# Hybrid layer: memory attention, mLSTM, forgetting attention, gated merge and feed-forward

A Trainium2 kernel in raw Bass, and a series of changes to it. Each change is traced through the code, then its result is given.

The kernel walks nine phases of matmul jobs, each cut into units of two K tiles whose weights pass through a ring of four slots. The sync engine loads raw weights, the scalar engine rounds them to a high part, and the tensor engine accumulates three high/low products into two alternating bank pairs of `acc`. The vector engine evacuates each job in `finish_job` and counts it on `acc_read`. While one group is projected, the attention steps of the group before run at fixed units through `att`, ordered by `step_pe`, `step_dve`, `step_act` and `y_done`. From `merge` on, finished tiles are transposed through `att` banks 0 and 1 under `tile_turned`, `tile_hi` and `tile_lo`.

## The inputs

The reference program's inputs, by name, type and shape:

~~~text
x: float32 [1, 256, 2048]
mem: float32 [1, 256, 2048]
norm_mix: float32 [1, 2048]
w_in: float32 [1, 2048, 14352]
b_in: float32 [1, 14352]
conv_w: float32 [1, 4, 2048]
conv_b: float32 [1, 2048]
mlstm_norm: float32 [1, 1024]
norm_mem: float32 [1, 2048]
w_mem_kv: float32 [1, 2048, 2048]
w_br_fox: float32 [1, 1024, 2048]
w_br_mlstm: float32 [1, 1024, 2048]
w_br_mem: float32 [1, 1024, 2048]
w_out: float32 [1, 2048, 2048]
norm_ffn: float32 [1, 2048]
w_ffn_in: float32 [1, 2048, 11264]
w_ffn_out: float32 [1, 5632, 2048]
norm_final: float32 [2048]
~~~

## The kernel

This version passes the check below. Parts that the changes do not touch are left out, as marked.

~~~python
from contextlib import ExitStack
import concourse.bass as bass
from concourse import mybir
F32 = mybir.dt.float32
F32R = mybir.dt.float32r
ALU = mybir.AluOpType
ACT = mybir.ActivationFunctionType
AX_X = mybir.AxisListType.X
P = 128
SEQ = 256
TT = SEQ // P
D = 2048
KD = D // P
NCOL = 512
UK = 2
NT = D // NCOL
EPS = 1e-6
MEM_LEN = 256
FOX_H, FOX_D = 8, 128
ML_H, ML_D = 4, 256
MEM_H, MEM_D = 4, 256
W = 1024
KW = W // P
D_FF = -(-8 * D // (3 * 256)) * 256
FT = D_FF // NCOL
FT_A = (FT + 1) // 2
RING = 4
LEAD = RING - 1
GROUPS = 4
GC = W // GROUPS
FOX_Q, FOX_F = 0, 3 * W
ML_Q = FOX_F + FOX_H
ML_V = ML_Q + 2 * W
ML_I = ML_Q + 3 * W
ML_O = ML_I + 2 * ML_H
MEM_Q = ML_O + W
GATES = MEM_Q + W
SMALL = FOX_H + 2 * ML_H
class Job:
    def __init__(self, lhs, kts, width, loads=1):
        self.lhs, self.kts, self.width, self.loads = lhs, kts, width, loads
        self.units = kts // UK
class Phase:
    def __init__(self, name, jobs, iters):
        self.name, self.jobs, self.iters = name, jobs, iters
        self.units = [(j, k) for j, job in enumerate(jobs) for k in range(job.units)]
def phases():
    out = [
        Phase("mem", [Job("mem", KD, NCOL, 2), Job("u", KD, GC)], GROUPS),
        Phase("ml", [Job("u", KD, NCOL, 2), Job("u", KD, NCOL, 2)], GROUPS),
        Phase("fox", [Job("u", KD, NCOL, 2), Job("u", KD, GC)], GROUPS),
        Phase("merge", [Job("u", KD, NCOL, 2), Job("y_mem", KW, NCOL), Job("u", KD, NCOL),
                        Job("y_ml", KW, NCOL), Job("u", KD, NCOL), Job("y_fox", KW, NCOL)], NT),
        Phase("out", [Job("merged", KD, NCOL, 2)] + [Job("merged", KD, NCOL)] * (NT - 1), 1),
        Phase("ffn_a", [Job("u", KD, NCOL), Job("u", KD, NCOL)], FT_A),
        Phase("down_a", [Job("hidden", FT_A * NCOL // P, NCOL)] * NT, 1),
        Phase("ffn_b", [Job("u", KD, NCOL), Job("u", KD, NCOL)], FT - FT_A),
        Phase("down_b", [Job("hidden", (FT - FT_A) * NCOL // P, NCOL)] * NT, 1),
    ]
    unit = job = 0
    loads = [0] * RING
    for p in out:
        p.unit0, p.job0, p.loads0 = unit, job, list(loads)
        p.per_slot = [sum(p.jobs[j].loads for j, _ in p.units[s::RING]) for s in range(RING)]
        loads = [a + b * p.iters for a, b in zip(loads, p.per_slot)]
        unit += len(p.units) * p.iters
        job += len(p.jobs) * p.iters
        assert len(p.units) % RING == 0 and len(p.jobs) % 2 == 0
    for p, q in zip(out, out[1:]):
        assert p.iters == 1 or p.jobs[0].loads == q.jobs[0].loads
    return out, unit
PHASES, UNITS = phases()
PHASE = {p.name: p for p in PHASES}
LINKS = {"mem": 2, "ml": 8, "fox": 5, "merge": 6, "ffn_a": 0, "ffn_b": 0}
class Chain:
    def __init__(self, engine, sem, links):
        self.engine, self.sem, self.links, self.n, self.turn = engine, sem, links, 0, None
    def link(self, instruction):
        instruction.then_inc(self.sem, 1)
        self.n += 1
        value = self.n if self.turn is None else self.turn + self.n
        self.engine.wait_ge(self.sem, value)
    def enter(self, i, first, phase):
        self.per = self.links[phase]
        self.turn, self.at = (i - first) * self.per, self.n
    def leave(self, turns):
        assert self.n - self.at == self.per, (self.n - self.at, self.per)
        self.n, self.turn = self.at + self.per * turns, None
def peeled(i):
    return isinstance(i, int)
def run_phases(engine, iteration, chain=None):
    for prev, phase in zip([None] + PHASES, PHASES):
        iteration(phase, 0, prev)
# ... lines 94 to 100 left out
def hybrid_layer(nc, x, mem, norm_mix, w_in, b_in, conv_w, conv_b, mlstm_norm, norm_mem, w_mem_kv,
# ... lines 102 to 104 left out
    def at(name, shape, dt, offset):
        return nc.alloc_sbuf_tensor_at(name, shape, dt, offset=offset)
# ... lines 107 to 114 left out
    with ctx:
        def sem(name):
            return ctx.enter_context(nc.semaphore(name))
# ... lines 118 to 130 left out
        KB = 1024
# ... lines 132 to 179 left out
        V_MIX, V_MEM, V_FFN, V_CB, V_CW = 0, KD, 2 * KD, 3 * KD, 4 * KD
        ssq = sb("ssq", [P, 4, TT, NT])
        rstd = sb("rstd", [P, 4, TT])
        stat = sb("stat", [P, 4, 4])
        acc = ctx.enter_context(nc.psum_tensor("acc", [P, 4, NCOL], F32))
        att = ctx.enter_context(nc.psum_tensor("att", [P, 4, NCOL], F32))
        raw_full = [sem(f"raw_full{s}") for s in range(RING)]
        hi_done, split_done, unit_used = sem("hi_done"), sem("split_done"), sem("unit_used")
        acc_read = sem("acc_read")
        bias_full = [sem("bias_full0"), sem("bias_full1")]
        consts, vecs_in, vecs_turned, vecs_done = sem("consts"), sem("vecs_in"), sem("vecs_turned"), sem("vecs_done")
        mem_here, x_here, small_here, small_bias_here, res_here, final_here = (
            sem("mem_here"), sem("x_here"), sem("small_here"), sem("small_bias_here"), sem("res_here"), sem("final_here"))
        start_turned, start_hi, start_lo = sem("start_turned"), sem("start_hi"), sem("start_lo")
        squared, mean_sq, rooted, rstd_done = sem("squared"), sem("mean_sq"), sem("rooted"), sem("rstd_done")
        small_hi_done, small_split, small_mm, small_act, small_dve, small_pe = (
            sem("small_hi_done"), sem("small_split"), sem("small_mm"), sem("small_act"), sem("small_dve"),
            sem("small_pe"))
        step_pe = {b: sem(f"{b}_step_pe") for b in ("mem", "ml", "fox")}
        step_dve = {b: sem(f"{b}_step_dve") for b in ("mem", "ml", "fox")}
        step_act = {b: sem(f"{b}_step_act") for b in ("mem", "ml", "fox")}
        y_hi = {b: sem(f"{b}_y_hi") for b in ("mem", "ml", "fox")}
        y_done = {b: sem(f"{b}_y_done") for b in ("mem", "ml", "fox")}
        gate_done = sem("gate_done")
# ... lines 204 to 207 left out
        PE_STEPS = {"mem": 4, "ml": 4, "fox": 5}
        DVE_STEPS = {"mem": 4, "ml": 6, "fox": 5}
        ACT_STEPS = {"mem": 3, "ml": 7, "fox": 4}
        TILE0 = {"merge": 0, "out": NT, "ffn_a": 2 * NT, "ffn_b": 2 * NT + FT_A}
        def iteration_units(phase, i):
            for u, (j, k) in enumerate(phase.units):
                yield i * len(phase.units) + (phase.unit0 + u), u % RING, u, j, phase.jobs[j], k
        def job_number(phase, i, j):
            return i * len(phase.jobs) + (phase.job0 + j)
        def pair(w, first, step, i, rows):
            v = w[:, first:first + 2 * step].rearrange("(k p) (g c) -> p k g c", p=P, g=2)
            return v[:, rows, :, bass.ds(i * GC, GC)]
        def flat(w, cols, rows):
            return w.rearrange("(k p) c -> p k c", p=P)[:, rows, cols]
        def source(phase, i, j, k):
            rows = slice(k * UK, (k + 1) * UK)
            if phase.name == "mem":
                return pair(w_mem_kv[0], 0, W, i, rows) if j == 0 else \
                    flat(w_in[0], bass.ds(i * GC + MEM_Q, GC), rows)
            if phase.name == "ml":
                return pair(w_in[0], ML_Q, W, i, rows) if j == 0 else pair(w_in[0], ML_V, ML_O - ML_V, i, rows)
            if phase.name == "fox":
                return pair(w_in[0], FOX_Q, W, i, rows) if j == 0 else \
                    flat(w_in[0], bass.ds(i * GC + 2 * W, GC), rows)
            if phase.name == "merge":
                b = 2 - j // 2
                if j % 2 == 0:
                    return flat(w_in[0], bass.ds(i * NCOL + (GATES + b * D), NCOL), rows)
                return flat((w_br_fox, w_br_mlstm, w_br_mem)[b][0], bass.ds((i - 1) * NCOL + NCOL, NCOL), rows)
            if phase.name == "out":
                return flat(w_out[0], slice(j * NCOL, (j + 1) * NCOL), rows)
            tile0 = 0 if phase.name.endswith("a") else FT_A
            if phase.name.startswith("ffn"):
                return flat(w_ffn_in[0], bass.ds(i * NCOL + (tile0 * NCOL + j * D_FF), NCOL), rows)
            kt0 = tile0 * NCOL // P
            rows = slice(kt0 + k * UK, kt0 + (k + 1) * UK)
            return flat(w_ffn_out[0], slice(j * NCOL, (j + 1) * NCOL), rows)
        def bias_of(phase, j):
            if phase.name == "mem":
                return (1, 0, 1) if j == 1 else None
            if phase.name in ("ml", "fox"):
                return (j, 0, 1)
            if phase.name == "merge" and j % 2 == 0:
                return ((j // 2) % 2, j // 4, 2 - (j // 2) % 2)
            return None
        BIAS0 = {"mem": (0, 0), "ml": (0, GROUPS), "fox": (GROUPS, 2 * GROUPS), "merge": (2 * GROUPS, 3 * GROUPS)}
        def bias_number(phase, i, j):
            slot, k, per = bias_of(phase, j)
            return slot, i * per + (BIAS0[phase.name][slot] + k)
        def bias_source(phase, i, j):
            b = b_in[0]
            if phase.name == "mem":
                v = b[bass.ds(i * GC + MEM_Q, GC)]
            elif phase.name == "merge":
                v = b[bass.ds(i * NCOL + (GATES + (2 - j // 2) * D), NCOL)]
            elif phase.name == "fox" and j == 1:
                v = b[bass.ds(i * GC + 2 * W, GC)]
            else:
                first, step = ((FOX_Q, W) if phase.name == "fox" else (ML_Q, W) if j == 0 else (ML_V, ML_O - ML_V))
                v = b[first:first + 2 * step].rearrange("(g c) -> g c", g=2)[:, bass.ds(i * GC, GC)]
            return v.partition_broadcast(P)
        @block.sync
        def _(sp):
            def iteration(phase, i, prev):
                for n, slot, u, j, job, k in iteration_units(phase, i):
                    if k == 0 and bias_of(phase, j):
                        bslot, number = bias_number(phase, i, j)
                        if not (peeled(i) and phase.unit0 == 0):
                            sp.wait_ge(acc_read, job_number(phase, i, j) - 1)
                        sp.dma_start(bias[:, bslot, 0:job.width] if job.width != NCOL or phase.name == "merge" else
                                     bias[:, bslot, :].rearrange("p (g c) -> p g c", g=2),
                                     bias_source(phase, i, j)).then_inc(bias_full[bslot], 16)
                    if not (peeled(i) and phase.unit0 == 0 and u < RING):
                        sp.wait_ge(split_done, n - (RING - 1))
                    src = source(phase, i, j, k)
                    if job.loads == 1:
                        sp.dma_start(w_raw[:, slot, :, 0:job.width], src).then_inc(raw_full[slot], 16)
                    else:
                        for g in range(2):
                            half = src[:, :, g, :] if len(src.shape) == 4 else src[:, :, g * GC:(g + 1) * GC]
                            sp.dma_start(w_raw[:, slot, :, g * GC:(g + 1) * GC], half).then_inc(raw_full[slot], 16)
                    if phase.name == "out" and u == 2 * LEAD:
                        sp.wait_ge(unit_used, PHASE["out"].unit0)
                        sp.dma_start(res[:], x[0].rearrange("(t p) c -> p t c", p=P)).then_inc(res_here, 16)
                        sp.dma_start(g_final[:], norm_final.partition_broadcast(P)).then_inc(final_here, 16)
            run_phases(sp, iteration)
            for n in range(NT):
                for t in range(TT):
                    sp.wait_ge(final_done, n * TT + t + 1)
                    sp.dma_start(out[0, t * P:(t + 1) * P, n * NCOL:(n + 1) * NCOL],
                                 res[:, t, n * NCOL:(n + 1) * NCOL]).then_inc(stored, 16)
            sp.wait_ge(stored, 16 * NT * TT)
        @block.gpsimd
        def _(pool):
# ... lines 302 to 318 left out
        def _(pe):
            def turn(dst, src):
                return pe.matmul(dst, src, ident[0:src.shape[0], 0:src.shape[0]], is_transpose=True)
            def start_group(g):
                if g == 0:
                    pe.wait_ge(mem_here, 16)
                if g == KD // 2:
                    pe.wait_ge(x_here, 16)
                if g >= 4:
                    pe.wait_ge(start_lo, g - 3)
# ... lines 329 to 355 left out
                    turn(att[:, 3, t * ML_H:(t + 1) * ML_H], a_ml[:, t * P:(t + 1) * P])
                for t in range(TT):
                    last = turn(att[:, 2, t * ML_H:(t + 1) * ML_H], fm_ml[:, t * P:(t + 1) * P])
                last.then_inc(small_pe, 1)
            def mem_turn_qk(a):
                pe.wait_ge(acc_read, a * 2 + (PHASE["mem"].job0 + 2))
                pe.wait_ge(y_done["mem"], a * 1)
                for d in range(2):
                    for t in range(TT):
                        turn(att[:, 0, d * SEQ + t * P:d * SEQ + (t + 1) * P], buf_b[:, t, 0, d * P:(d + 1) * P])
                        last = turn(att[:, 1, d * SEQ + t * P:d * SEQ + (t + 1) * P],
                                    buf_a[:, t, d * P:(d + 1) * P])
                last.then_inc(step_pe["mem"], 1)
            def mem_scores(a):
                pe.wait_ge(step_dve["mem"], a * DVE_STEPS["mem"] + 1)
                pe.wait_ge(step_act["mem"], a * ACT_STEPS["mem"] + 1)
# ... lines 372 to 376 left out
                last.then_inc(step_pe["mem"], 1)
            def mem_turn_p(a):
                pe.wait_ge(step_dve["mem"], a * DVE_STEPS["mem"] + 3)
                for m in range(2):
# ... lines 381 to 383 left out
                last.then_inc(step_pe["mem"], 1)
            def mem_values(a):
                pe.wait_ge(step_dve["mem"], a * DVE_STEPS["mem"] + 4)
                for e in range(2):
# ... lines 388 to 391 left out
                last.then_inc(step_pe["mem"], 1)
            def ml_turn_qk(a):
                pe.wait_ge(acc_read, a * 2 + (PHASE["ml"].job0 + 2))
                for g in range(4):
                    for t in range(TT):
                        last = turn(att[:, g // 2, (g % 2) * SEQ + t * P:(g % 2) * SEQ + (t + 1) * P],
                                    buf_a[:, t, g * P:(g + 1) * P])
                last.then_inc(step_pe["ml"], 1)
            def ml_scores(a):
                pe.wait_ge(step_dve["ml"], a * DVE_STEPS["ml"] + 2)
                pe.wait_ge(y_done["ml"], a * 1)
                for s, cols, ts in ((0, slice(0, SEQ), slice(0, SEQ)), (1, slice(SEQ, SEQ + P), slice(P, SEQ))):
                    for d in range(2):
                        pe.matmul(att[:, 2, cols], buf_t[:, 2 + d, s * P:(s + 1) * P], buf_t[:, d, ts],
                                  start=(d == 0), stop=(d == 1))
                last = pe.matmul(att[:, 3, 0:SEQ], plus_one[:], buf_f[0:ML_H, 0, :], start=True, stop=True)
                last.then_inc(step_pe["ml"], 1)
            def ml_values(a):
                pe.wait_ge(step_dve["ml"], a * DVE_STEPS["ml"] + 4)
                p_t = buf_p[:, 2:4, :].rearrange("p a b -> p (a b)")
# ... lines 412 to 415 left out
                last.then_inc(step_pe["ml"], 1)
            def ml_turn_y(a):
                pe.wait_ge(step_dve["ml"], a * DVE_STEPS["ml"] + 6)
                for e in range(2):
# ... lines 420 to 422 left out
                last.then_inc(step_pe["ml"], 1)
            def fox_turn_qk(a):
                pe.wait_ge(acc_read, a * 2 + (PHASE["fox"].job0 + 2))
                for h in range(2):
                    for g in range(2):
                        for t in range(TT):
                            last = turn(att[:, h, g * SEQ + t * P:g * SEQ + (t + 1) * P],
                                        buf_a[:, t, g * GC + h * P:g * GC + (h + 1) * P])
                last.then_inc(step_pe["fox"], 1)
            def fox_scores(a):
                pe.wait_ge(step_dve["fox"], a * DVE_STEPS["fox"] + 2)
                pe.wait_ge(step_act["fox"], a * ACT_STEPS["fox"] + 1)
                pe.wait_ge(y_done["fox"], a * 1)
                for h in range(2):
                    for t, cols, n in ((0, slice(0, P), P), (1, slice(P, P + SEQ), SEQ)):
                        pe.matmul(att[:, 2 + h, cols], buf_x[:, 2 * h, t * P:(t + 1) * P],
                                  buf_x[:, 2 * h + 1, 0:n], start=True, stop=False)
                        last = pe.matmul(att[:, 2 + h, cols], minus_one[:], buf_f[:, h, 0:n],
                                         start=False, stop=True)
                    last.then_inc(step_pe["fox"], 1)
            def fox_turn_p(a):
                pe.wait_ge(step_dve["fox"], a * DVE_STEPS["fox"] + 4)
                for h in range(2):
# ... lines 446 to 448 left out
                last.then_inc(step_pe["fox"], 1)
            def fox_values(a):
                pe.wait_ge(step_dve["fox"], a * DVE_STEPS["fox"] + 5)
                pe.wait_ge(step_act["fox"], a * ACT_STEPS["fox"] + 4)
# ... lines 453 to 455 left out
                              p_t[:, 0:SEQ], start=True, stop=False)
                    last = pe.matmul(att[:, 2, h * SEQ + P:(h + 1) * SEQ], buf_b[:, 1, 0, h * P:(h + 1) * P],
                                     p_t[:, SEQ:SEQ + P], start=False, stop=True)
                last.then_inc(step_pe["fox"], 1)
            def turn_tile(src, q, jobs):
                pe.wait_ge(acc_read, jobs)
                pe.wait_ge(tile_lo, q * 2)
                for b in range(2):
                    for k in range(2):
                        for t in range(TT):
                            last = turn(att[:, b, k * SEQ + t * P:k * SEQ + (t + 1) * P],
                                        src[:, t, (2 * b + k) * P:(2 * b + k + 1) * P])
                    last.then_inc(tile_turned, 1)
            ATTENTION = {"mem": {0: mem_turn_qk, 2: mem_scores, 4: mem_turn_p, 6: mem_values},
                         "ml": {0: ml_turn_qk, 5: ml_scores, 8: ml_values, 12: ml_turn_y},
                         "fox": {0: fox_turn_qk, 3: fox_scores, 7: fox_turn_p, 10: fox_values}}
            def after_unit(phase, i, prev, u):
                if prev is None:
                    if 4 + u < KD:
                        start_group(4 + u)
                elif prev.name in ATTENTION:
                    if u in ATTENTION[prev.name]:
                        ATTENTION[prev.name][u](GROUPS - 1 if peeled(i) else i - 1)
                if phase.name == "ml" and prev.name == "mem":
                    for at_unit, do in ((8, small_products), (10, small_turn), (12, small_back)):
                        if u == at_unit:
                            do()
                    if u == 15:
                        pe.wait_ge(y_done["mem"], GROUPS)
                        pe.wait_ge(small_dve, 4)
                        pe.wait_ge(small_act, 3)
                if phase.name == "fox" and prev.name == "ml" and u == 15:
                    pe.wait_ge(y_done["ml"], GROUPS)
                if phase.name == "merge" and prev.name == "merge" and u == 1:
                    turn_tile(merged, i - 1, job_number(phase, i, 0))
                if phase.name == "out" and u % (KD // UK) == 1:
                    j = u // (KD // UK)
                    if j == 0:
                        turn_tile(merged, NT - 1, job_number(phase, i, 0))
                    else:
                        turn_tile(res[:, :, (j - 1) * NCOL:j * NCOL], NT + j - 1, job_number(phase, i, j))
                if phase.name == "ffn_a" and u == 1:
                    if prev.name == "out":
                        turn_tile(res[:, :, (NT - 1) * NCOL:NT * NCOL], 2 * NT - 1, job_number(phase, i, 0))
                    else:
                        turn_tile(buf_a, i + (TILE0["ffn_a"] - 1), job_number(phase, i, 0))
                if phase.name == "ffn_b" and u == 1 and prev.name == "ffn_b":
                    turn_tile(buf_a, i + (TILE0["ffn_b"] - 1), job_number(phase, i, 0))
                if phase.name in ("down_a", "down_b") and u == 1:
                    turn_tile(buf_a, TILE0["ffn_b"] - 1 if phase.name == "down_a" else TILE0["ffn_b"] + FT - FT_A - 1,
                              job_number(phase, i, 0))
            def ready_operand(phase, i, prev, j, k):
                if prev is None:
                    pe.wait_ge(start_lo, (KD // UK) * j + k + 1)
                if phase.name == "merge" and prev.name == "fox" and j == 5 and k == 0:
                    pe.wait_ge(y_done["fox"], GROUPS)
                if phase.name == "merge" and prev.name == "fox" and j == 1 and k == 0:
                    pe.wait_ge(y_done["mem"], GROUPS)
                    pe.wait_ge(y_done["ml"], GROUPS)
                per_tile = NCOL // P // UK
                if phase.name == "out" and j == 0 and k in (0, (NT - 1) * per_tile):
                    pe.wait_ge(tile_lo, 2 * (NT - 1 if k == 0 else NT))
                if phase.name == "ffn_a" and prev.name == "out" and j == 0 and k in (0, (NT - 1) * per_tile):
                    pe.wait_ge(tile_lo, 2 * (2 * NT - 1 if k == 0 else 2 * NT))
                if phase.name in ("down_a", "down_b") and j == 0:
                    tiles = phase.jobs[0].kts * P // NCOL
                    done = TILE0["ffn_a"] + (FT_A if phase.name == "down_a" else FT)
                    if k in (0, (tiles - 1) * per_tile):
                        pe.wait_ge(tile_lo, 2 * (done - 1 if k == 0 else done))
            def iteration(phase, i, prev):
                for n, slot, u, j, job, k in iteration_units(phase, i):
                    if k == 0 and prev is not None:
                        pe.wait_ge(acc_read, job_number(phase, i, j) - 1)
                    ready_operand(phase, i, prev, j, k)
                    pe.wait_ge(split_done, n + 1)
                    hi, lo = lhs[job.lhs]
                    for kk in range(UK):
                        kt = k * UK + kk
                        for t in range(TT):
                            for a, b in ((hi, w_hi), (hi, w_lo), (lo, w_hi)):
                                last = pe.matmul(acc[:, 2 * (j % 2) + t, 0:job.width],
                                                 a[:, kt, t * P:(t + 1) * P], b[:, slot, kk, 0:job.width],
                                                 start=(kt == 0 and a is hi and b is w_hi),
                                                 stop=(kt == job.kts - 1 and a is lo))
                    last.then_inc(unit_used, 1)
                    after_unit(phase, i, prev, u)
            pe.wait_ge(consts, 1)
            pe.wait_ge(vecs_in, 96)
            turn(att[:, 3, 0:P], vec_rows[:])
            turn(att[:, 3, P:P + KW], ml_rows[:]).then_inc(vecs_turned, 1)
            for g in range(3):
                start_group(g)
            pe.wait_ge(vecs_done, 1)
            start_group(3)
            run_phases(pe, iteration)
        @block.scalar
        def _(act):
            def round_unit(n, slot, number, width, first):
                act.wait_ge(raw_full[slot], number * 16)
                if not first:
                    act.wait_ge(unit_used, n - (RING - 1))
                act.activation(w_hi[:, slot, :, 0:width], w_raw[:, slot, :, 0:width], ACT.Copy).then_inc(hi_done, 1)
# ... lines 558 to 576 left out
            def small_round():
                act.wait_ge(small_here, 32)
                act.activation(small_hi[:], small_raw[:], ACT.Copy).then_inc(small_hi_done, 1)
            def small_log():
# ... lines 581 to 649 left out
            def fox_y(a):
                act.wait_ge(step_pe["fox"], a * 5 + 5)
                act.activation(y["fox"][0][:, bass.ds(a * 2, 2), :], att[:, 2, :].rearrange("p (e t) -> p e t", e=2),
                               ACT.Copy).then_inc(y_hi["fox"], 1)
            def tile_hi_part(dst, kt0, q, gain=None):
                for b in range(2):
                    act.wait_ge(tile_turned, q * 2 + b + 1)
# ... lines 657 to 665 left out
            def square_tile(which, n, ready):
                act.wait_ge(ready[0], ready[1])
                for t in range(TT):
                    act.activation(scratch[:], res[:, t, n * NCOL:(n + 1) * NCOL], ACT.Square,
                                   accum_out=ssq[:, which, t, n:n + 1]).then_inc(squared, 1)
                    if not (n == NT - 1 and t == TT - 1 and which == 3):
                        act.wait_ge(squared, (which * TT if which < 2 else 2 * TT + (which - 2) * TT * NT) + n * TT + t + 1)
            ATTENTION = {"mem": {0: mem_k, 2: mem_exp, 6: mem_y},
                         "ml": {0: ml_pad, 2: ml_sigmoids, 5: ml_exp, 9: ml_square, 12: ml_y},
                         "fox": {0: fox_qk, 3: fox_exp, 7: fox_p, 10: fox_y}}
            def after_unit(phase, i, prev, u, n):
                last_of_job = u + 1 == len(phase.units) or phase.units[u + 1][1] == 0
                if prev is None:
                    if 4 + u < KD:
                        start_group(4 + u)
                    if u == 5:
                        square_start(0)
                    if u == 6:
                        root(0)
                    if u == 12:
                        square_start(1)
                    if u == 13:
                        root(1)
                elif prev.name in ATTENTION:
                    if u in ATTENTION[prev.name]:
                        ATTENTION[prev.name][u](GROUPS - 1 if peeled(i) else i - 1)
                if phase.name == "ml" and prev.name == "mem":
                    for at_unit, do in ((6, small_round), (9, small_log), (12, small_floor)):
                        if u == at_unit:
                            do()
                if phase.name == "merge":
                    if u == 1 and prev.name == "merge":
                        tile_hi_part(merged_hi, (i - 1) * 4, i - 1)
                    if last_of_job and phase.units[u][0] % 2 == 0:
                        j = phase.units[u][0] // 2
                        act.wait_ge(acc_read, job_number(phase, i, 2 * j) + 1)
                        act.activation(gate[:], gate[:], ACT.Sigmoid).then_inc(gate_done, 1)
                if phase.name == "out":
                    j = u // (KD // UK)
                    if u % (KD // UK) == 1:
                        if j == 0:
                            tile_hi_part(merged_hi, (NT - 1) * 4, NT - 1)
                        else:
                            tile_hi_part(u_hi, (j - 1) * 4, NT + j - 1, V_FFN)
                    if last_of_job:
                        square_tile(2, j, (acc_read, job_number(phase, i, j) + 1))
                if phase.name in ("ffn_a", "ffn_b"):
                    if u == 1:
                        if prev.name == "out":
                            tile_hi_part(u_hi, (NT - 1) * 4, 2 * NT - 1, V_FFN)
                        elif prev is phase:
                            tile_hi_part(h_hi, (i - 1) * 4, i + (TILE0[phase.name] - 1))
                    if prev.name == "out" and u == 3:
                        root(2)
                    if last_of_job and phase.units[u][0] == 0:
                        act.wait_ge(unit_used, n + 1)
                        act.wait_ge(rstd_done, 3)
                        for t in range(TT):
                            act.activation(gate[:, t, :], acc[:, t, :], ACT.Sigmoid,
                                           scale=rstd[:, 2, t:t + 1]).then_inc(ffn_sig, 1)
                if phase.name in ("down_a", "down_b"):
                    if u == 1:
                        tiles = FT_A if phase.name == "down_a" else FT - FT_A
                        q = TILE0["ffn_a"] + (FT_A if phase.name == "down_a" else FT) - 1
                        tile_hi_part(h_hi, (tiles - 1) * 4, q)
                    if last_of_job and phase.name == "down_b":
                        j = phase.units[u][0]
                        square_tile(3, j, (acc_read, job_number(phase, i, j) + 1))
# ... lines 734 to 752 left out
            def iteration(phase, i, prev):
                for n, slot, u, j, job, k in iteration_units(phase, i):
                    ahead(phase, i, u)
                    after_unit(phase, i, prev, u, n)
            act.dma_start(mem_in[:], mem[0].rearrange("(t p) c -> p t c", p=P)).then_inc(mem_here, 16)
            rows = lambda v: v.rearrange("(r c) -> r c", c=P)
            act.dma_start(ml_rows[:], rows(mlstm_norm[0])).then_inc(vecs_in, 16)
            for r0, v in ((V_MIX, norm_mix[0]), (V_MEM, norm_mem[0]), (V_FFN, norm_ffn[0]), (V_CB, conv_b[0])):
                act.dma_start(vec_rows[r0:r0 + KD, :], rows(v)).then_inc(vecs_in, 16)
            act.dma_start(vec_rows[V_CW:V_CW + 4 * KD, :],
                          conv_w[0].rearrange("j (r c) -> (j r) c", c=P)).then_inc(vecs_in, 16)
            act.dma_start(x_in[:], x[0].rearrange("(t p) c -> p t c", p=P)).then_inc(x_here, 16)
            small_w = w_in[0].rearrange("(k p) c -> p k c", p=P)
            act.dma_start(small_raw[:, :, 0:FOX_H], small_w[:, :, FOX_F:FOX_F + FOX_H]).then_inc(small_here, 16)
            act.dma_start(small_raw[:, :, FOX_H:SMALL], small_w[:, :, ML_I:ML_I + 2 * ML_H]).then_inc(small_here, 16)
            act.dma_start(small_bias[:, 0:FOX_H], b_in[0, FOX_F:FOX_F + FOX_H].partition_broadcast(P)
                          ).then_inc(small_bias_here, 16)
            act.dma_start(small_bias[:, FOX_H:SMALL], b_in[0, ML_I:ML_I + 2 * ML_H].partition_broadcast(P)
                          ).then_inc(small_bias_here, 16)
            for u in range(LEAD):
                round_unit(u, u, PHASES[0].jobs[0].loads, NCOL, True)
            act.wait_ge(vecs_done, 1)
            for g in range(4):
                start_group(g)
            run_phases(act, iteration)
            root(3)
        @block.vector
        def _(dve):
# ... lines 781 to 809 left out
            def small_remainder():
                dve.wait_ge(small_hi_done, 1)
                dve.tensor_tensor(small_lo[:], small_raw[:], small_hi[:].bitcast(F32), ALU.subtract
                                  ).then_inc(small_split, 1)
            def small_logits():
                dve.wait_ge(small_mm, 1)
                dve.wait_ge(small_bias_here, 32)
                for t in range(TT):
                    last = dve.scalar_tensor_tensor(z[:, t, :], att[:, 3, t * SMALL:(t + 1) * SMALL],
                                                    rstd[:, 1, t:t + 1], small_bias[:], ALU.mult, ALU.add)
                link(last)
                dve.scalar_tensor_tensor(z_abs[:], z[:], -1.0, z[:], ALU.mult, ALU.max).then_inc(small_dve, 1)
            def small_log_sigmoid():
# ... lines 823 to 837 left out
            def y_lo(b, a):
                dve.wait_ge(y_hi[b], a + 1)
                bank = 1 if b == "mem" else 2
                dve.tensor_tensor(y[b][1][:, bass.ds(a * 2, 2), :], att[:, bank, :].rearrange("p (e t) -> p e t", e=2),
                                  y[b][0][:, bass.ds(a * 2, 2), :].bitcast(F32), ALU.subtract
                                  ).then_inc(y_done[b], 1)
            def mem_q(a):
                dve.wait_ge(step_pe["mem"], a * 4 + 1)
                dve.tensor_scalar(buf_x[:, 0:2, 0:SEQ], att[:, 0, :].rearrange("p (d t) -> p d t", d=2),
                                  MEM_D ** -0.5, None, ALU.mult).then_inc(step_dve["mem"], 1)
            def mem_max(a):
                dve.wait_ge(step_pe["mem"], a * 4 + 2)
# ... lines 850 to 862 left out
            def mem_y(a):
                y_lo("mem", a)
# ... lines 865 to 920 left out
            def ml_y(a):
                dve.wait_ge(y_hi["ml"], a + 1)
                for e in range(2):
                    last = dve.scalar_tensor_tensor(
# ... lines 925 to 927 left out
                        ALU.mult, ALU.subtract)
                last.then_inc(y_done["ml"], 1)
            def fox_qk(a):
                for h in range(2):
# ... lines 932 to 960 left out
            def fox_y(a):
                y_lo("fox", a)
            def tile_lo_part(hi, lo, kt0, q, gain=None):
                for b in range(2):
                    dve.wait_ge(tile_hi, q * 2 + b + 1)
# ... lines 966 to 969 left out
                    else:
                        for k in range(2):
                            kt = kt0 + 2 * b + k
                            last = dve.scalar_tensor_tensor(lo[:, kt, :], att[:, b, k * SEQ:(k + 1) * SEQ],
                                                            vec[:, gain + kt:gain + kt + 1],
                                                            hi[:, kt, :].bitcast(F32), ALU.mult, ALU.subtract)
                    last.then_inc(tile_lo, 1)
            ATTENTION = {"mem": {0: mem_q, 2: mem_max, 4: mem_p, 6: mem_y},
                         "ml": {0: ml_conv_1, 1: ml_conv_2, 3: ml_silu, 5: ml_weights, 8: ml_denominator,
                                9: ml_output, 12: ml_y},
                         "fox": {0: fox_qk, 3: fox_max, 7: fox_p, 10: fox_y}}
            def finish_job(phase, i, prev, j, n):
                job = phase.jobs[j]
                bank = 2 * (j % 2)
                number = job_number(phase, i, j)
                dve.wait_ge(unit_used, n + 1)
                if not (peeled(i) and phase.job0 == 0 and j == 0):
                    dve.wait_ge(acc_read, number)
                b = bias_of(phase, j)
                if b:
                    slot, load = bias_number(phase, i, j)
                    dve.wait_ge(bias_full[slot], load * 16 + 16)
                if phase.name in ATTENTION:
                    if prev is not None:
                        a = GROUPS - 1 if peeled(i) else i - 1
                        steps = {"mem": (4, 1), "ml": (1, 3), "fox": (1, 5)}[prev.name][j]
                        dve.wait_ge(step_pe[prev.name], a * PE_STEPS[prev.name] + steps)
# ... lines 997 to 1012 left out
                elif phase.name == "merge":
                    dve.wait_ge(gate_done, i * 3 + (j // 2 + 1))
                    if j == 1 and not peeled(i):
                        dve.wait_ge(tile_turned, i * 2)
                    for t in range(TT):
                        if j == 1:
                            last = dve.tensor_tensor(merged[:, t, :], acc[:, bank + t, :], gate[:, t, :], ALU.mult)
                        else:
                            link(dve.tensor_tensor(scratch[:], acc[:, bank + t, :], gate[:, t, :], ALU.mult))
                            last = dve.tensor_tensor(merged[:, t, :], merged[:, t, :], scratch[:], ALU.add)
                            if t + 1 < TT:
                                link(last)
                elif phase.name in ("out", "down_a", "down_b"):
                    if phase.name == "out" and j == 0:
                        dve.wait_ge(res_here, 16)
                    cols = slice(j * NCOL, (j + 1) * NCOL)
                    for t in range(TT):
                        last = dve.tensor_tensor(res[:, t, cols], acc[:, bank + t, :], res[:, t, cols], ALU.add)
                elif j == 0:
                    tiles = 0 if phase.name == "ffn_a" else FT_A
                    for t in range(TT):
                        dve.wait_ge(ffn_sig, i * TT + (tiles * TT + t + 1))
                        last = dve.scalar_tensor_tensor(merged[:, t, :], acc[:, bank + t, :], rstd[:, 2, t:t + 1],
                                                        gate[:, t, :], ALU.mult, ALU.mult)
                else:
                    dve.wait_ge(tile_turned, i * 2 + 2 * TILE0[phase.name])
                    for t in range(TT):
                        last = dve.scalar_tensor_tensor(buf_a[:, t, :], acc[:, bank + t, :], rstd[:, 2, t:t + 1],
                                                        merged[:, t, :], ALU.mult, ALU.mult)
                last.then_inc(acc_read, 1)
            def after_unit(phase, i, prev, u, n):
                if prev is None and u == 7:
                    invert(0)
                if prev is None and u == 15:
                    invert(1)
                if u + 1 == len(phase.units) or phase.units[u + 1][1] == 0:
                    finish_job(phase, i, prev, phase.units[u][0], n)
                if prev is None:
                    if 4 + u < KD:
                        start_group(4 + u)
                    if u == 6:
                        mean_square(0, TT, 1)
                    if u == 13:
                        mean_square(1, 2 * TT, 1)
                elif prev.name in ATTENTION and u in ATTENTION[prev.name]:
                    ATTENTION[prev.name][u](GROUPS - 1 if peeled(i) else i - 1)
                if phase.name == "ml" and prev.name == "mem":
                    for at_unit, do in ((7, small_remainder), (9, small_logits), (10, small_log_sigmoid),
                                        (11, small_scans), (12, small_columns)):
                        if u == at_unit:
                            do()
                    if u == 12:
                        dve.memset(buf_x[:, :, 0:3], 0.0)
                if phase.name == "merge" and prev is phase and u == 1:
                    tile_lo_part(merged_hi, merged_lo, (i - 1) * 4, i - 1)
                if phase.name == "out" and u % (KD // UK) == 1:
                    j = u // (KD // UK)
                    if j == 0:
                        tile_lo_part(merged_hi, merged_lo, (NT - 1) * 4, NT - 1)
                    else:
                        tile_lo_part(u_hi, u_lo, (j - 1) * 4, NT + j - 1, V_FFN)
                if phase.name in ("ffn_a", "ffn_b") and u == 1:
                    if prev.name == "out":
                        tile_lo_part(u_hi, u_lo, (NT - 1) * 4, 2 * NT - 1, V_FFN)
                        mean_square(2, 2 * TT + TT * NT, NT)
                    elif prev is phase:
                        tile_lo_part(h_hi, h_lo, (i - 1) * 4, i + (TILE0[phase.name] - 1))
                if phase.name == "ffn_a" and prev.name == "out" and u == 4:
                    invert(2)
                if phase.name in ("down_a", "down_b") and u == 1:
                    tiles = FT_A if phase.name == "down_a" else FT - FT_A
                    q = TILE0["ffn_a"] + (FT_A if phase.name == "down_a" else FT) - 1
                    tile_lo_part(h_hi, h_lo, (tiles - 1) * 4, q)
# ... lines 1086 to 1106 left out
            invert(3)
            dve.wait_ge(final_here, 16)
            for n in range(NT):
                cols = slice(n * NCOL, (n + 1) * NCOL)
# ... lines 1111 to 1113 left out
def kernel(x, mem, norm_mix, w_in, b_in, conv_w, conv_b, mlstm_norm, norm_mem, w_mem_kv, w_br_fox,
# ... lines 1115 to 1125 left out
    for name, value in given.items():
        a = np.ascontiguousarray(value)
        arrays["in_" + name] = a
        args[name] = nc.dram_tensor("in_" + name, a.shape, mb.dt.from_np(a.dtype), kind="ExternalInput").ap()
    out = nc.dram_tensor("out_y", (1, SEQ, D), mb.dt.float32, kind="ExternalOutput").ap()
# ... lines 1131 to 1133 left out
~~~

## The check

Each version is built for the chip and then run in the instruction-level simulator with its race detector on. The run must end, and the outputs must be finite and agree with the reference within bounds. A version can fail by a data race (a PSUM bank conflict among them), a semaphore race, a deadlock, NaN or inf, wrong values, a read of memory that it has not written, or a refusal by the build. The simulator fills memory that was never written with NaN and refuses most reads of bytes that still belong to an earlier tile.

## Change 1, to the kernel above

~~~diff
--- before.py
+++ after.py
@@ -983,8 +983,6 @@
                 bank = 2 * (j % 2)
                 number = job_number(phase, i, j)
                 dve.wait_ge(unit_used, n + 1)
-                if not (peeled(i) and phase.job0 == 0 and j == 0):
-                    dve.wait_ge(acc_read, number)
                 b = bias_of(phase, j)
                 if b:
                     slot, load = bias_number(phase, i, j)
~~~

The change removes the wait on `acc_read` that `finish_job` made on the vector engine before every job's evacuation of `acc` except the first. Two things are to be checked: whether every read of `merged` in the later `merge` jobs still follows the completed write of the job before, and whether the second `ffn_a` and `ffn_b` job reads `merged` only after the first job's writes have landed.

In a `merge` turn, jobs 1, 3 and 5 touch `merged`, each behind `dve.wait_ge(gate_done, i * 3 + (j // 2 + 1))`. The scalar engine raises `gate_done` only after `act.wait_ge(acc_read, job_number(phase, i, 2 * j) + 1)`, with `j` half the even job. For job 3 that count is job 2's number plus one, which is job 3's own `number`; job 5 gets job 4's plus one. `last.then_inc(acc_read, 1)` closes each job once, so the count includes the last `merged` write of job 1 or job 3. The removed wait asked for the same value.

In the ffn phases, job 0 writes `merged[:, 0, :]`, then `merged[:, 1, :]`, and job 1 reads them in that order on the same strict FIFO queue. The Trainium skill, "VectorE: DVE Perf Modes", places the stale read between consecutive operations and says one intervening operation removes it. Job 1 stands behind `dve.wait_ge(unit_used, n + 1)`, which the tensor engine raises only after `pe.wait_ge(split_done, n + 1)`, and the split counted there was issued on the vector queue behind both of job 0's writes. Both reads find landed data.

Verdict: it passes the check.

Result: the version passed the check.

## Change 2, on top of change 1

~~~diff
--- before.py
+++ after.py
@@ -71,7 +71,7 @@
     return out, unit
 PHASES, UNITS = phases()
 PHASE = {p.name: p for p in PHASES}
-LINKS = {"mem": 2, "ml": 8, "fox": 5, "merge": 6, "ffn_a": 0, "ffn_b": 0}
+LINKS = {"mem": 2, "ml": 8, "fox": 5, "merge": 4, "ffn_a": 0, "ffn_b": 0}
 class Chain:
     def __init__(self, engine, sem, links):
         self.engine, self.sem, self.links, self.n, self.turn = engine, sem, links, 0, None
@@ -188,8 +188,8 @@
         acc_read = sem("acc_read")
         bias_full = [sem("bias_full0"), sem("bias_full1")]
         consts, vecs_in, vecs_turned, vecs_done = sem("consts"), sem("vecs_in"), sem("vecs_turned"), sem("vecs_done")
-        mem_here, x_here, small_here, small_bias_here, res_here, final_here = (
-            sem("mem_here"), sem("x_here"), sem("small_here"), sem("small_bias_here"), sem("res_here"), sem("final_here"))
+        mem_here, x_here, small_here, res_here, final_here = (
+            sem("mem_here"), sem("x_here"), sem("small_here"), sem("res_here"), sem("final_here"))
         start_turned, start_hi, start_lo = sem("start_turned"), sem("start_hi"), sem("start_lo")
         squared, mean_sq, rooted, rstd_done = sem("squared"), sem("mean_sq"), sem("rooted"), sem("rstd_done")
         small_hi_done, small_split, small_mm, small_act, small_dve, small_pe = (
@@ -766,9 +766,9 @@
             act.dma_start(small_raw[:, :, 0:FOX_H], small_w[:, :, FOX_F:FOX_F + FOX_H]).then_inc(small_here, 16)
             act.dma_start(small_raw[:, :, FOX_H:SMALL], small_w[:, :, ML_I:ML_I + 2 * ML_H]).then_inc(small_here, 16)
             act.dma_start(small_bias[:, 0:FOX_H], b_in[0, FOX_F:FOX_F + FOX_H].partition_broadcast(P)
-                          ).then_inc(small_bias_here, 16)
+                          ).then_inc(small_here, 16)
             act.dma_start(small_bias[:, FOX_H:SMALL], b_in[0, ML_I:ML_I + 2 * ML_H].partition_broadcast(P)
-                          ).then_inc(small_bias_here, 16)
+                          ).then_inc(small_here, 16)
             for u in range(LEAD):
                 round_unit(u, u, PHASES[0].jobs[0].loads, NCOL, True)
             act.wait_ge(vecs_done, 1)
@@ -813,7 +813,7 @@
                                   ).then_inc(small_split, 1)
             def small_logits():
                 dve.wait_ge(small_mm, 1)
-                dve.wait_ge(small_bias_here, 32)
+                dve.wait_ge(small_here, 64)
                 for t in range(TT):
                     last = dve.scalar_tensor_tensor(z[:, t, :], att[:, 3, t * SMALL:(t + 1) * SMALL],
                                                     rstd[:, 1, t:t + 1], small_bias[:], ALU.mult, ALU.add)
@@ -1018,8 +1018,6 @@
                         else:
                             link(dve.tensor_tensor(scratch[:], acc[:, bank + t, :], gate[:, t, :], ALU.mult))
                             last = dve.tensor_tensor(merged[:, t, :], merged[:, t, :], scratch[:], ALU.add)
-                            if t + 1 < TT:
-                                link(last)
                 elif phase.name in ("out", "down_a", "down_b"):
                     if phase.name == "out" and j == 0:
                         dve.wait_ge(res_here, 16)
@@ -1034,6 +1032,7 @@
                                                         gate[:, t, :], ALU.mult, ALU.mult)
                 else:
                     dve.wait_ge(tile_turned, i * 2 + 2 * TILE0[phase.name])
+                    dve.wait_ge(acc_read, number)
                     for t in range(TT):
                         last = dve.scalar_tensor_tensor(buf_a[:, t, :], acc[:, bank + t, :], rstd[:, 2, t:t + 1],
                                                         merged[:, t, :], ALU.mult, ALU.mult)
~~~

The change drops one link per later `merge` job, counts the `small_bias` loads on `small_here`, and makes the second ffn job wait on `acc_read`. Two things are to be checked: whether the second row tile's product overwrites `scratch` only after the first tile's add has read it, and whether `small_here` at 32 in `small_round` means both `small_raw` loads have landed.

Jobs 3 and 5 each link two products into `scratch`, so a `merge` turn makes 4 links, the number `LINKS` now holds and `leave` asserts. The strict FIFO vector queue carries product 0, add 0, product 1. The link after product 0 covers the read by add 0. Add 0 only reads `scratch`, and product 1 is queued behind it with no wait on its completion. The new `acc_read` wait in the ffn branch asks for jobs issued earlier on the same engine, so it is met.

`small_here` now takes 16 from each of four loads, 64 in all: two fill `small_raw`, two fill `small_bias`, and no wait separates them. `small_round` still waits for 32 and then copies all of `small_raw`. By the Trainium skill, "DMA: Bandwidth & Descriptors", each 16 is one increment from each of 16 engines that finish independently. Eight engines done with all four loads give 8 × 4 = 32 while the other eight have delivered none of their partitions. The `small_bias` increments can therefore satisfy `act.wait_ge(small_here, 32)` with `small_raw` incomplete, which is a semaphore race.

Verdict: it fails with a semaphore race.

Result: the version failed with a semaphore race.

~~~text
SemaphoreRace: Activation (I-7674) waits for semaphore $116 small_here >= 32, which can be met by Activation (I-7394) (incremented it to 16), Activation (I-7395) (incremented it to 32) and also by Activation (I-7396) (incremented it to 48), Activation (I-7397) (incremented it to 64): on hardware the wait may pass after either.
~~~

## Change 3, to the kernel above

~~~diff
--- before.py
+++ after.py
@@ -399,7 +399,6 @@
                 last.then_inc(step_pe["ml"], 1)
             def ml_scores(a):
                 pe.wait_ge(step_dve["ml"], a * DVE_STEPS["ml"] + 2)
-                pe.wait_ge(y_done["ml"], a * 1)
                 for s, cols, ts in ((0, slice(0, SEQ), slice(0, SEQ)), (1, slice(SEQ, SEQ + P), slice(P, SEQ))):
                     for d in range(2):
                         pe.matmul(att[:, 2, cols], buf_t[:, 2 + d, s * P:(s + 1) * P], buf_t[:, d, ts],
@@ -432,7 +431,6 @@
             def fox_scores(a):
                 pe.wait_ge(step_dve["fox"], a * DVE_STEPS["fox"] + 2)
                 pe.wait_ge(step_act["fox"], a * ACT_STEPS["fox"] + 1)
-                pe.wait_ge(y_done["fox"], a * 1)
                 for h in range(2):
                     for t, cols, n in ((0, slice(0, P), P), (1, slice(P, P + SEQ), SEQ)):
                         pe.matmul(att[:, 2 + h, cols], buf_x[:, 2 * h, t * P:(t + 1) * P],
~~~

The change removes the tensor engine's waits on `y_done` from `ml_scores` and `fox_scores`. Two things are to be checked: whether the remaining `step_dve["ml"]` wait puts `ml_scores`' writes to `att` after the previous group's `ml_y` reads, and whether the remaining waits in `fox_scores` put its writes to `att` bank 2 after the previous group's `y_lo` has read that bank.

`ml_y(a - 1)` stands at unit 12 of turn a on the vector engine, and the steps of group a begin in turn a + 1. `DVE_STEPS["ml"]` is 6, so earlier groups supply `a * 6` increments and `a * DVE_STEPS["ml"] + 2` needs two from group a. The Trainium skill, "PSUM — Partial Sum Buffer", gives VectorE a strict FIFO queue, so those follow `ml_y(a - 1)`. `ml_turn_qk(a)`, ahead of `ml_scores(a)`, also waits on `acc_read` for the job closed at unit 15 of turn a, behind that `ml_y`. The `att` reads are over before `ml_scores` writes banks 2 and 3.

In bank 2, the scalar `fox_y(a - 1)` reads first and raises `y_hi["fox"]`; `y_lo` waits for it and reads at unit 10 of turn a. `fox_scores(a)` still needs `step_dve["fox"]` at `a * 5 + 2`. Groups before a supply only `a * 5`, so two increments come from group a, queued behind that `y_lo`. `fox_turn_qk(a)` again waits for the `acc_read` of unit 15. Bank 2 has been read before it is rewritten.

Verdict: it passes the check.

Result: the version passed the check.

## Change 4, on top of change 3

~~~diff
--- before.py
+++ after.py
@@ -359,7 +359,6 @@
                 last.then_inc(small_pe, 1)
             def mem_turn_qk(a):
                 pe.wait_ge(acc_read, a * 2 + (PHASE["mem"].job0 + 2))
-                pe.wait_ge(y_done["mem"], a * 1)
                 for d in range(2):
                     for t in range(TT):
                         turn(att[:, 0, d * SEQ + t * P:d * SEQ + (t + 1) * P], buf_b[:, t, 0, d * P:(d + 1) * P])
@@ -457,16 +456,21 @@
                 last.then_inc(step_pe["fox"], 1)
             def turn_tile(src, q, jobs):
                 pe.wait_ge(acc_read, jobs)
-                pe.wait_ge(tile_lo, q * 2)
                 for b in range(2):
                     for k in range(2):
                         for t in range(TT):
                             last = turn(att[:, b, k * SEQ + t * P:k * SEQ + (t + 1) * P],
                                         src[:, t, (2 * b + k) * P:(2 * b + k + 1) * P])
                     last.then_inc(tile_turned, 1)
-            ATTENTION = {"mem": {0: mem_turn_qk, 2: mem_scores, 4: mem_turn_p, 6: mem_values},
-                         "ml": {0: ml_turn_qk, 5: ml_scores, 8: ml_values, 12: ml_turn_y},
-                         "fox": {0: fox_turn_qk, 3: fox_scores, 7: fox_turn_p, 10: fox_values}}
+            def tile_split(q):
+                pe.wait_ge(tile_lo, q * 2 + 2)
+            def y_split(b):
+                def wait(a):
+                    pe.wait_ge(y_done[b], a + 1)
+                return wait
+            ATTENTION = {"mem": {0: mem_turn_qk, 2: mem_scores, 4: mem_turn_p, 6: mem_values, 9: y_split("mem")},
+                         "ml": {0: ml_turn_qk, 5: ml_scores, 8: ml_values, 12: ml_turn_y, 15: y_split("ml")},
+                         "fox": {0: fox_turn_qk, 3: fox_scores, 7: fox_turn_p, 10: fox_values, 13: y_split("fox")}}
             def after_unit(phase, i, prev, u):
                 if prev is None:
                     if 4 + u < KD:
@@ -479,29 +483,32 @@
                         if u == at_unit:
                             do()
                     if u == 15:
-                        pe.wait_ge(y_done["mem"], GROUPS)
                         pe.wait_ge(small_dve, 4)
                         pe.wait_ge(small_act, 3)
-                if phase.name == "fox" and prev.name == "ml" and u == 15:
-                    pe.wait_ge(y_done["ml"], GROUPS)
-                if phase.name == "merge" and prev.name == "merge" and u == 1:
-                    turn_tile(merged, i - 1, job_number(phase, i, 0))
-                if phase.name == "out" and u % (KD // UK) == 1:
-                    j = u // (KD // UK)
+                q = tile_turned_in(phase, i, prev, u, 1)
+                if q is not None:
+                    turn_tile(*q)
+                q = tile_turned_in(phase, i, prev, u, 5)
+                if q is not None:
+                    tile_split(q[1])
+            def tile_turned_in(phase, i, prev, u, place):
+                jobs = job_number(phase, i, phase.units[u][0])
+                j, k = phase.units[u]
+                if k != place:
+                    return None
+                if phase.name == "merge" and prev is phase and j == 0:
+                    return merged, i - 1, jobs
+                if phase.name == "out":
                     if j == 0:
-                        turn_tile(merged, NT - 1, job_number(phase, i, 0))
-                    else:
-                        turn_tile(res[:, :, (j - 1) * NCOL:j * NCOL], NT + j - 1, job_number(phase, i, j))
-                if phase.name == "ffn_a" and u == 1:
-                    if prev.name == "out":
-                        turn_tile(res[:, :, (NT - 1) * NCOL:NT * NCOL], 2 * NT - 1, job_number(phase, i, 0))
-                    else:
-                        turn_tile(buf_a, i + (TILE0["ffn_a"] - 1), job_number(phase, i, 0))
-                if phase.name == "ffn_b" and u == 1 and prev.name == "ffn_b":
-                    turn_tile(buf_a, i + (TILE0["ffn_b"] - 1), job_number(phase, i, 0))
-                if phase.name in ("down_a", "down_b") and u == 1:
-                    turn_tile(buf_a, TILE0["ffn_b"] - 1 if phase.name == "down_a" else TILE0["ffn_b"] + FT - FT_A - 1,
-                              job_number(phase, i, 0))
+                        return merged, NT - 1, jobs
+                    return res[:, :, (j - 1) * NCOL:j * NCOL], NT + j - 1, jobs
+                if phase.name == "ffn_a" and prev.name == "out" and j == 0:
+                    return res[:, :, (NT - 1) * NCOL:NT * NCOL], 2 * NT - 1, jobs
+                if phase.name in ("ffn_a", "ffn_b") and prev is phase and j == 0:
+                    return buf_a, i + (TILE0[phase.name] - 1), jobs
+                if phase.name in ("down_a", "down_b") and j == 0:
+                    return buf_a, TILE0["ffn_a"] + (FT_A if phase.name == "down_a" else FT) - 1, jobs
+                return None
             def ready_operand(phase, i, prev, j, k):
                 if prev is None:
                     pe.wait_ge(start_lo, (KD // UK) * j + k + 1)
@@ -764,9 +771,9 @@
             act.dma_start(small_raw[:, :, 0:FOX_H], small_w[:, :, FOX_F:FOX_F + FOX_H]).then_inc(small_here, 16)
             act.dma_start(small_raw[:, :, FOX_H:SMALL], small_w[:, :, ML_I:ML_I + 2 * ML_H]).then_inc(small_here, 16)
             act.dma_start(small_bias[:, 0:FOX_H], b_in[0, FOX_F:FOX_F + FOX_H].partition_broadcast(P)
-                          ).then_inc(small_bias_here, 16)
+                          ).then_inc(small_here, 16)
             act.dma_start(small_bias[:, FOX_H:SMALL], b_in[0, ML_I:ML_I + 2 * ML_H].partition_broadcast(P)
-                          ).then_inc(small_bias_here, 16)
+                          ).then_inc(small_here, 16)
             for u in range(LEAD):
                 round_unit(u, u, PHASES[0].jobs[0].loads, NCOL, True)
             act.wait_ge(vecs_done, 1)
@@ -811,7 +818,7 @@
                                   ).then_inc(small_split, 1)
             def small_logits():
                 dve.wait_ge(small_mm, 1)
-                dve.wait_ge(small_bias_here, 32)
+                dve.wait_ge(small_here, 64)
                 for t in range(TT):
                     last = dve.scalar_tensor_tensor(z[:, t, :], att[:, 3, t * SMALL:(t + 1) * SMALL],
                                                     rstd[:, 1, t:t + 1], small_bias[:], ALU.mult, ALU.add)
~~~

The change replaces `y_done` and `tile_lo` waits of the tensor engine with `y_split` and `tile_split`, gathers the `turn_tile` calls into `tile_turned_in`, and counts the `small_bias` loads on `small_here`. Two things are to be checked: whether `y_split` and `tile_split` precede every rewrite of the `att` banks they guard, and whether `small_round`'s wait for 32 guarantees that all of `small_raw` has landed.

On the tensor engine the `y_split` waits stand at units 9, 15 and 13 for mem, ml and fox and ask for `y_done[b]` at `a + 1`. The next group's `mem_turn_qk`, `ml_turn_qk` or `fox_turn_qk` comes at unit 0 of the following turn, behind that wait. `tile_split` asks for `tile_lo` at `q * 2 + 2` after k = 5 of the job whose k = 1 turned tile q. Tiles run from q = 0 to 18 in order, so tile q + 1 enters banks 0 and 1 after both halves of tile q are split. The moved waits hold.

Four loads now raise `small_here`: `small_raw` columns 0:8 and 8:16, then `small_bias` 0:8 and 8:16. Full arrival is 4 × 16 = 64, but `small_round` passes at 32 and copies every column of `small_raw`. The 16 engines post their increments independently. Ten engines with three increments and one with two make 32, while five have posted none. Increments of the `small_bias` loads thus stand in for missing `small_raw` partitions, and `act.wait_ge(small_here, 32)` is a semaphore race.

Verdict: it fails with a semaphore race.

Result: the version failed with a semaphore race.

~~~text
SemaphoreRace: Activation (I-7678) waits for semaphore $116 small_here >= 32, which can be met by Activation (I-7398) (incremented it to 16), Activation (I-7399) (incremented it to 32) and also by Activation (I-7400) (incremented it to 48), Activation (I-7401) (incremented it to 64): on hardware the wait may pass after either.
~~~

## Change 5, to the kernel above

~~~diff
--- before.py
+++ after.py
@@ -359,7 +359,6 @@
                 last.then_inc(small_pe, 1)
             def mem_turn_qk(a):
                 pe.wait_ge(acc_read, a * 2 + (PHASE["mem"].job0 + 2))
-                pe.wait_ge(y_done["mem"], a * 1)
                 for d in range(2):
                     for t in range(TT):
                         turn(att[:, 0, d * SEQ + t * P:d * SEQ + (t + 1) * P], buf_b[:, t, 0, d * P:(d + 1) * P])
@@ -432,7 +431,6 @@
             def fox_scores(a):
                 pe.wait_ge(step_dve["fox"], a * DVE_STEPS["fox"] + 2)
                 pe.wait_ge(step_act["fox"], a * ACT_STEPS["fox"] + 1)
-                pe.wait_ge(y_done["fox"], a * 1)
                 for h in range(2):
                     for t, cols, n in ((0, slice(0, P), P), (1, slice(P, P + SEQ), SEQ)):
                         pe.matmul(att[:, 2 + h, cols], buf_x[:, 2 * h, t * P:(t + 1) * P],
@@ -459,16 +457,21 @@
                 last.then_inc(step_pe["fox"], 1)
             def turn_tile(src, q, jobs):
                 pe.wait_ge(acc_read, jobs)
-                pe.wait_ge(tile_lo, q * 2)
                 for b in range(2):
                     for k in range(2):
                         for t in range(TT):
                             last = turn(att[:, b, k * SEQ + t * P:k * SEQ + (t + 1) * P],
                                         src[:, t, (2 * b + k) * P:(2 * b + k + 1) * P])
                     last.then_inc(tile_turned, 1)
-            ATTENTION = {"mem": {0: mem_turn_qk, 2: mem_scores, 4: mem_turn_p, 6: mem_values},
-                         "ml": {0: ml_turn_qk, 5: ml_scores, 8: ml_values, 12: ml_turn_y},
-                         "fox": {0: fox_turn_qk, 3: fox_scores, 7: fox_turn_p, 10: fox_values}}
+            def tile_split(q):
+                pe.wait_ge(tile_lo, q * 2 + 2)
+            def y_split(b):
+                def wait(a):
+                    pe.wait_ge(y_done[b], a + 1)
+                return wait
+            ATTENTION = {"mem": {0: mem_turn_qk, 2: mem_scores, 4: mem_turn_p, 6: mem_values, 9: y_split("mem")},
+                         "ml": {0: ml_turn_qk, 5: ml_scores, 8: ml_values, 12: ml_turn_y, 15: y_split("ml")},
+                         "fox": {0: fox_turn_qk, 3: fox_scores, 7: fox_turn_p, 10: fox_values, 13: y_split("fox")}}
             def after_unit(phase, i, prev, u):
                 if prev is None:
                     if 4 + u < KD:
@@ -481,29 +484,32 @@
                         if u == at_unit:
                             do()
                     if u == 15:
-                        pe.wait_ge(y_done["mem"], GROUPS)
                         pe.wait_ge(small_dve, 4)
                         pe.wait_ge(small_act, 3)
-                if phase.name == "fox" and prev.name == "ml" and u == 15:
-                    pe.wait_ge(y_done["ml"], GROUPS)
-                if phase.name == "merge" and prev.name == "merge" and u == 1:
-                    turn_tile(merged, i - 1, job_number(phase, i, 0))
-                if phase.name == "out" and u % (KD // UK) == 1:
-                    j = u // (KD // UK)
+                q = tile_turned_in(phase, i, prev, u, 1)
+                if q is not None:
+                    turn_tile(*q)
+                q = tile_turned_in(phase, i, prev, u, 5)
+                if q is not None:
+                    tile_split(q[1])
+            def tile_turned_in(phase, i, prev, u, place):
+                jobs = job_number(phase, i, phase.units[u][0])
+                j, k = phase.units[u]
+                if k != place:
+                    return None
+                if phase.name == "merge" and prev is phase and j == 0:
+                    return merged, i - 1, jobs
+                if phase.name == "out":
                     if j == 0:
-                        turn_tile(merged, NT - 1, job_number(phase, i, 0))
-                    else:
-                        turn_tile(res[:, :, (j - 1) * NCOL:j * NCOL], NT + j - 1, job_number(phase, i, j))
-                if phase.name == "ffn_a" and u == 1:
-                    if prev.name == "out":
-                        turn_tile(res[:, :, (NT - 1) * NCOL:NT * NCOL], 2 * NT - 1, job_number(phase, i, 0))
-                    else:
-                        turn_tile(buf_a, i + (TILE0["ffn_a"] - 1), job_number(phase, i, 0))
-                if phase.name == "ffn_b" and u == 1 and prev.name == "ffn_b":
-                    turn_tile(buf_a, i + (TILE0["ffn_b"] - 1), job_number(phase, i, 0))
-                if phase.name in ("down_a", "down_b") and u == 1:
-                    turn_tile(buf_a, TILE0["ffn_b"] - 1 if phase.name == "down_a" else TILE0["ffn_b"] + FT - FT_A - 1,
-                              job_number(phase, i, 0))
+                        return merged, NT - 1, jobs
+                    return res[:, :, (j - 1) * NCOL:j * NCOL], NT + j - 1, jobs
+                if phase.name == "ffn_a" and prev.name == "out" and j == 0:
+                    return res[:, :, (NT - 1) * NCOL:NT * NCOL], 2 * NT - 1, jobs
+                if phase.name in ("ffn_a", "ffn_b") and prev is phase and j == 0:
+                    return buf_a, i + (TILE0[phase.name] - 1), jobs
+                if phase.name in ("down_a", "down_b") and j == 0:
+                    return buf_a, TILE0["ffn_a"] + (FT_A if phase.name == "down_a" else FT) - 1, jobs
+                return None
             def ready_operand(phase, i, prev, j, k):
                 if prev is None:
                     pe.wait_ge(start_lo, (KD // UK) * j + k + 1)
~~~

The change replaces `y_done` waits of the tensor engine and its `tile_lo` wait in `turn_tile` with `y_split` and `tile_split`. Two things are to be checked: whether each `turn_tile` writes `att` banks 0 and 1 only after the previous tile's `tile_lo_part` has read them, and whether each `y_split` wait can be met where it stands and precedes the next group's writes.

`turn_tile` runs after k = 1 and `tile_split` after k = 5 of the same job, both selected by `tile_turned_in`. Every such job reaches k = 5: `merge` job 0, the `out` jobs and `ffn_a` and `ffn_b` job 0 have 8 units, `down_a` 12 and `down_b` 10. The tiles are q = 0 to 2 in `merge`, 3 to 6 in `out`, 7 to 12 in `ffn_a`, 13 in `down_a`, 14 to 17 in `ffn_b` and 18 in `down_b`. `tile_lo_part` raises `tile_lo` twice per tile, once per bank. So `q * 2 + 2` means banks 0 and 1 are read before tile q + 1 is turned into them.

`mem_values` and both other engines' `mem_y` stand at unit 6, and `y_split("mem")` at 9; for fox the units are 10 and 13, for ml 12 and 15. `y_done` needs `y_hi`, which needs tensor work issued at the earlier unit, so no wait closes on itself. The next group's `mem_turn_qk` and `fox_scores` run in the following turn, at units 0 and 3, after `y_done` has reached `a + 1`. The banks that `y_lo` reads, 1 and 2, are free by then.

Verdict: it passes the check.

Result: the version passed the check.

## Change 6, on top of change 5

~~~diff
--- before.py
+++ after.py
@@ -398,7 +398,6 @@
                 last.then_inc(step_pe["ml"], 1)
             def ml_scores(a):
                 pe.wait_ge(step_dve["ml"], a * DVE_STEPS["ml"] + 2)
-                pe.wait_ge(y_done["ml"], a * 1)
                 for s, cols, ts in ((0, slice(0, SEQ), slice(0, SEQ)), (1, slice(SEQ, SEQ + P), slice(P, SEQ))):
                     for d in range(2):
                         pe.matmul(att[:, 2, cols], buf_t[:, 2 + d, s * P:(s + 1) * P], buf_t[:, d, ts],
@@ -457,6 +456,7 @@
                 last.then_inc(step_pe["fox"], 1)
             def turn_tile(src, q, jobs):
                 pe.wait_ge(acc_read, jobs)
+                pe.wait_ge(tile_lo, q * 2)
                 for b in range(2):
                     for k in range(2):
                         for t in range(TT):
~~~

The change removes the `y_done` wait from `ml_scores` and puts a wait on `tile_lo` back at the head of `turn_tile`. Two things are to be checked: whether the `step_dve["ml"]` and `y_split` waits order `ml_scores`' writes to `att` after the previous group's `ml_y` reads, and whether `tile_lo` can reach `q * 2` before each `turn_tile` without waiting on later tensor-engine work.

`y_split("ml")` stands at unit 15 of the turn that handles group a - 1 and waits for `y_done["ml"]` at a. `ml_y(a - 1)` raises it with `last.then_inc(y_done["ml"], 1)` on its final `att` read, after the scalar engine's `y_hi["ml"]`. `ml_scores(a)` runs at unit 5 of the next turn, behind that wait on the same engine. The removed line asked for the same value, `a * 1`. `step_dve["ml"]` at `a * 6 + 2` adds two increments of group a, issued behind `ml_y(a - 1)` on the FIFO vector queue. The banks are free when `ml_scores` writes.

`turn_tile` now asks for `tile_lo` at `q * 2`. Tile q - 1 was turned at k = 1 of an earlier job, and at k = 5 of that job `tile_split(q - 1)` waited for `(q - 1) * 2 + 2`, which is `q * 2`. Tiles run 0 to 18 without a gap, and tile 0 asks for 0. The count comes from `tile_turned`, `tile_hi` and `tile_lo` of earlier tiles only. The restored wait is met when reached and cannot stall the tensor engine.

Verdict: it passes the check.

Result: the version passed the check.
